# A change to a kernel

A Trainium2 kernel in raw Bass. Each change is traced through the code before it is run; then its result is given, and at the end why.

## The inputs

From the reference program:

~~~python
D_MODEL = 1024
BATCH = 1
SEQ = 512
DEPTH = 2
N_META = 16
EPS = 1e-6
ROPE_THETA = 10000.0
Q_BLOCK = 128
N_BRANCHES = 3
POOL_WINDOWS = (2, 4, 8, 16)
N_POOL_GROUPS = 4
C_A = D_MODEL
POOL_GROUP_DIM = C_A // N_POOL_GROUPS
RWKV_HEAD_DIM = 64
C_B = D_MODEL
RWKV_HEADS = C_B // RWKV_HEAD_DIM
RWKV_DECAY_RANK = 64
RWKV_A_RANK = 64
RWKV_GATE_RANK = 128
RWKV_VRES_RANK = 32
RWKV_GN_EPS = 64e-5
DSA_HEADS = 16
DSA_NOPE_DIM = 64
DSA_ROPE_DIM = 32
DSA_V_DIM = 64
C_C = DSA_HEADS * DSA_V_DIM
DSA_Q_RANK = 256
DSA_KV_RANK = 128
IDX_HEADS = 8
IDX_DIM = 64
IDX_ROPE_DIM = 32
MAX_TOPK = 256
N_GROUPS = 4
EXPERTS_PER_GROUP = 4
N_EXPERTS = N_GROUPS * EXPERTS_PER_GROUP
EXPERT_TOPK = 2
EXPERT_HIDDEN = 256
C_SHIFT = 3 * C_B + RWKV_DECAY_RANK + RWKV_A_RANK + RWKV_GATE_RANK
C_DSA_IN = DSA_Q_RANK + DSA_KV_RANK + DSA_ROPE_DIM + IDX_DIM + IDX_HEADS
C_IN = N_BRANCHES * D_MODEL + C_A + C_SHIFT + C_DSA_IN
kernel_name = 'hybrid_pool_rwkv7_dsa_hiermoe'
~~~

The reference program's inputs, by name, type and shape:

~~~text
x: float32 [1, 512, 1024]
meta_tokens: float32 [16, 1024]
norm_mix: float32 [2, 1024]
w_in: float32 [2, 1024, 7912]
mu_shift: float32 [2, 3328]
pool_w: float32 [2, 4, 256, 256]
pool_scale: float32 [2, 1024]
rwkv_w0: float32 [2, 1024]
rwkv_w2: float32 [2, 64, 1024]
rwkv_a0: float32 [2, 1024]
rwkv_a2: float32 [2, 64, 1024]
rwkv_g2: float32 [2, 128, 1024]
rwkv_k_k: float32 [2, 1024]
rwkv_k_a: float32 [2, 1024]
rwkv_r_k: float32 [2, 16, 64]
rwkv_ln_w: float32 [2, 1024]
rwkv_ln_b: float32 [2, 1024]
vres_w_down: float32 [1, 1024, 32]
vres_mu: float32 [1, 32]
vres_v0: float32 [1, 1024]
vres_v2: float32 [1, 32, 1024]
mla_q_norm: float32 [2, 256]
mla_kv_norm: float32 [2, 128]
mla_w_uq: float32 [2, 256, 1536]
mla_w_uk: float32 [2, 16, 128, 64]
mla_w_uv: float32 [2, 16, 128, 64]
idx_w_q: float32 [2, 256, 512]
idx_k_norm_w: float32 [2, 64]
idx_k_norm_b: float32 [2, 64]
w_proj_a: float32 [2, 1024, 1024]
w_proj_b: float32 [2, 1024, 1024]
w_proj_c: float32 [2, 1024, 1024]
w_out: float32 [2, 1024, 1024]
norm_ffn: float32 [2, 1024]
router_w_group: float32 [2, 1024, 4]
router_b_group: float32 [2, 4]
router_w_expert: float32 [2, 1024, 16]
router_b_expert: float32 [2, 16]
expert_w1: float32 [2, 16, 1024, 256]
expert_w3: float32 [2, 16, 1024, 256]
expert_w2: float32 [2, 16, 256, 1024]
norm_final: float32 [1024]
~~~

## The kernel

This version passes the check below. Parts that the changes do not touch are left out, as marked.

~~~python
import numpy as np
import concourse.bass as bass
from concourse import mybir
from contextlib import ExitStack
D, SEQ, N_META, DEPTH = 1024, 512, 16, 2
T = SEQ + N_META
P = 128
KD = D // P
HALF = T // 2
CH = 96
NCH = -(-T // CH)
TP = NCH * CH
RT = T // NCH
NPAIR = 8
RING = 4
EPS = 1e-6
GN_EPS = 64e-5
TOPK = min(256, SEQ // 4)
LEVELS = [2, 4, 8, 16, 32, 64]
NEG_CAUSAL, TAKEN, NEG_BIAS = -3.0e38, -3.2e38, -1.0e30
IDX_SCALE = 8 ** -0.5 * 64 ** -0.5
ATT_SCALE = (64 + 32) ** -0.5
POOL_WINDOWS = (2, 4, 8, 16)
ROUNDS = {"lowrank": 1, "pairs": 8, "merge_b": 4, "pool": 3, "merge_a": 4, "dsa_in": 2, "heads": 2,
          "merge_c": 4, "out": 2, "moe": 24}
FIRST, _n = {}, 0
for _k, _v in ROUNDS.items():
# ... lines 28 to 50 left out
class Steps:
    def __init__(self, sem, names):
        self.sem, self.names, self.next = sem, list(names), 0
        self.place = {n: i for i, n in enumerate(self.names)}
    def inc(self, name):
        assert self.names[self.next] == name, (self.names[self.next], name)
        self.next = (self.next + 1) % len(self.names)
        return self.sem
    def at(self, turn, name):
        return (turn + 1) * len(self.names) + self.place[name] + 1
    def before(self, turn, name):
        return turn * len(self.names) + self.place[name] + 1
def trunk_program(nc, x_t, consts, params, stream, out_t):
# ... lines 64 to 69 left out
    with ctx:
        def sb(name, shape):
            return ctx.enter_context(nc.sbuf_tensor(name, shape, f32))
        def sem(name):
            return ctx.enter_context(nc.semaphore(name))
# ... lines 75 to 79 left out
        ring = sb("ring", [P, RING, KD * P])
# ... lines 81 to 83 left out
        ps = ctx.enter_context(nc.psum_tensor("ps", [P, 8, 512], f32))
# ... lines 85 to 87 left out
        ident, ones, headones, perm, cos, sin = map(c, ("ident", "ones", "headones", "perm", "cos", "sin"))
        def pc(name, j=0, rows=P):
            o, n = PARAMS[name]
            return par[0:rows, ds(o + j, 1)] if not isinstance(j, int) else par[0:rows, o + j:o + j + 1]
# ... lines 92 to 104 left out
        def acc(bank, rows=slice(0, P)):
            return ps[rows, bank:bank + 2, 0:HALF]
        def two(ap):
            return ap.rearrange("p (a b) -> p a b", a=2)
# ... lines 109 to 115 left out
        def alone(eng):
            eng.sem_inc(passed[eng.engine.name], 1)
        phase_of = {"pe": 0, "dve": 0, "act": 0, "pool": 0}
        def next_phase(eng, me, layer):
# ... lines 120 to 126 left out
            alone(eng)
        norm_pe = Steps(sem("norm_pe"), ["sum"])
        norm_act = Steps(sem("norm_act"), ["sq0", "sq1", "sq2", "sq3", "sq4", "sq5", "sq6", "sq7", "sqrt"])
        norm_dve = Steps(sem("norm_dve"), ["mean"])
# ... lines 131 to 139 stand in the diff
                        + ["mean", "var"])
        pair_act = Steps(sem("pair_act"), ["tb", "tk", "tv"] + [f"t{lv}_{x}" for lv in LEVELS for x in range(3)]
                         + [f"{s}{i}" for i in range(NCH) for s in ("u", "o")] + ["sq", "std"])
        pair_dve = Steps(sem("pair_dve"), ["bonus"] + [f"gram{i}" for i in range(NCH)] + [f"one{x}" for x in range(3)]
                         + [f"nm{lv}_{x}" for lv in LEVELS for x in range(3)]
# ... lines 145 to 151 stand in the diff
        pool_pe = Steps(sem("pool_pe"), [f"p{j}" for j in range(8)] + [f"y{j}" for j in range(8)])
        pool_act = Steps(sem("pool_act"), [f"p{j}" for j in range(8)] + [f"y{j}" for j in range(8)])
        pool_dve = Steps(sem("pool_dve"), [f"p{j}" for j in range(8)])
        lat_pe = Steps(sem("lat_pe"), ["cq0", "cq1", "ckv", "kidx", "kr", "qsum", "kvsum", "mean", "var", "kperm",
                                       "rperm", "q0", "q1", "q2", "q3", "qp0", "qp1", "qp2", "qp3", "w"])
        lat_act = Steps(sem("lat_act"), ["cq0", "cq1", "ckv", "kidx", "kr", "sq", "std", "var", "std2",
# ... lines 158 to 200 left out
        lr_wa, lr_g, lr_v = t(T), t(T), t(T)
        raw_r, raw_k, raw_v = t(T + 1), t(T + 1), t(T + 1)
        pr, pk, pv = t(T), t(T), t(TP)
        tz, ta, tv, pg, pg_now = t(T), t(T), t(T), t(T), t(T)
        sqk, cum, kk, kh, bonus = t(T), t(T), t(T), t(T), t(T)
        G, Gi, Gx, vfb = t(T), t(T), t(T), t(T)
        ar = t(2, TP)
        bb, kb_ = t(TP), t(TP)
        arh = t(4, TP)
# ... lines 210 to 213 left out
        half_w0, half_a0, half_v0 = t(8), t(8), t(8)
# ... lines 215 to 217 left out
        inv_t = area_m(2 * NCH, CH, rows=CH)
        inv = area_m(2 * NCH, CH, rows=CH)
        lv_a = area_m(2 * NCH, CH, rows=CH)
        lv_as = [lv_a[:, 4 * x:4 * x + 4, :] for x in range(3)]
        lv_ts = [lv_t[:, 4 * x:4 * x + 4, :] for x in range(3)]
# ... lines 223 to 272 left out
        def _(pe):
            mm = nc.tensor.matmul
# ... lines 275 to 289 left out
            def let_go():
                pe.drain().then_inc(w_free[used.pop()], 1)
# ... lines 292 to 299 left out
            def halves(lhsT, rhs, bank, rows=slice(0, P), start=True, stop=True):
                for hf in range(2):
                    last = mm(ps[rows, bank + hf, 0:HALF], lhsT, rhs[:, hf * HALF:(hf + 1) * HALF],
                              start=start, stop=stop)
                return last
            def norm(turn, n=KD):
# ... lines 306 to 310 left out
            with pe.Fori(0, DEPTH) as l:
# ... lines 312 to 317 left out
                project(2, rnd, u, 4, low_pe.inc("vres"))
                release(3, rnd)
                next_phase(pe, "pe", l)
                def prepare(turn, rnd, first, last):
# ... lines 322 to 329 stand in the diff
                                pe.wait_ge(A.sem, A.at(turn, free))
                            halves(ring[rw, 0, n * P:(n + 1) * P], src[rw, :], b).then_inc(prep_pe.inc(name), 1)
                            if n == 3:
# ... lines 333 to 344 stand in the diff
                        if kb == 7:
                            mm_.then_inc(prep_pe.inc(name), 1)
# ... lines 347 to 353 stand in the diff
                    def act_did(name):
                        pe.wait_ge(A.sem, A.at(it, name))
                    def dve_did(name):
# ... lines 357 to 368 stand in the diff
                        else:
                            dve_did("bonus" if i == 3 else f"gram{i - 4}")
                        b = 2 * ((i + 1) % 4)
                        cc = slice(i * CH, (i + 1) * CH)
                        for hd in range(2):
                            a_r = arh[:, 2 * hd:2 * hd + 2, cc]
                            mm(ps[0:CH, b + hd, 0:2 * CH], bb[:, cc], a_r, start=True, stop=True)
# ... lines 376 to 408 stand in the diff
                        dve_did(f"nm{LEVELS[-1]}_2" if i == 0 else f"s{i - 1}")
                        mm(ps[0:CH, 0, 0:P], ar[:, 0, cc], state, start=True, stop=False, skip_group_check=True)
                        for hd in range(2):
# ... lines 412 to 424 stand in the diff
                        tr = tile_rows(i)
                        c2 = slice(i * CH, i * CH + tr)
                        mm(ps[:, 2, 0:tr], state, ar[:, 1, c2], start=True, stop=False, skip_group_check=True)
                        for hd in range(2):
                            rw = slice(64 * hd, 64 * hd + 64)
                            mm(ps[rw, 2, 0:tr], us[0:CH, rw], gr[:, 2 * i + hd, CH:CH + tr],
                               start=False, stop=False, skip_group_check=True)
                            last = mm(ps[rw, 2, 0:tr], tmv[:, rw], gr[:, 2 * i + hd, 3 * CH:3 * CH + tr],
                                      start=False, stop=True, skip_group_check=True)
                        last.then_inc(S.inc(f"o{i}"), 1)
                        if i < NCH - 1:
# ... lines 436 to 453 stand in the diff
                pair(NPAIR - 1, False)
                next_phase(pe, "pe", l)
                def merge(phase, k):
                    with pe.Fori(0, 4) as q:
                        it, rnd = l * 12 + 4 * k + q, rnd0 + FIRST[phase] + q
                        for n in range(2):
                            pe.wait_ge(merge_dve.sem, merge_dve.before(it, f"m{n}"))
# ... lines 461 to 488 left out
                def act_did(name):
                    pe.wait_ge(A.sem, A.at(l, name))
                def dve_did(name):
                    pe.wait_ge(V.sem, V.at(l, name))
# ... lines 493 to 550 left out
                    def act_did(name):
                        pe.wait_ge(A.sem, A.at(it, name))
                    def dve_did(name):
                        pe.wait_ge(V.sem, V.at(it, name))
# ... lines 555 to 664 left out
        def _(act):
# ... lines 666 to 670 left out
            def norm(turn):
# ... lines 672 to 675 left out
            with act.Fori(0, DEPTH) as l:
# ... lines 677 to 679 left out
                for name, dst, b in (("wa", raw_r, 0), ("g", raw_k, 2), ("vres", raw_v, 4)):
                    act.wait_ge(low_pe.sem, low_pe.at(l, name))
                    A_(two(dst[:, 1:]), acc(b), ACT.Copy).then_inc(low_act.inc(name), 1)
                act.wait_ge(low_dve.sem, low_dve.at(l, "shift"))
                A_(lr_wa[0:64, :], lr_wa[0:64, :], ACT.Tanh)
                A_(lr_g, lr_g, ACT.Tanh, scale=0.5).then_inc(low_act.inc("tanh"), 1)
                next_phase(act, "act", l)
                def evacuate(turn, q, *names):
# ... lines 688 to 702 stand in the diff
                    A_(G, cum, ACT.Exp)
                    A_(Gi, cum, ACT.Exp, scale=-1.0)
                    A_(Gx, Gx, ACT.Exp).then_inc(prep_act.inc("G"), 1)
                def key_squares(turn):
                    act.wait_ge(prep_dve.sem, prep_dve.at(turn, "kk"))
                    A_(sqk, kk, ACT.Square).then_inc(prep_act.inc("sq"), 1)
# ... lines 709 to 716 stand in the diff
                    def pe_did(name):
                        act.wait_ge(E.sem, E.at(it, name))
                    for k, (name, b) in enumerate((("tb", 2), ("tk", 4), ("tv", 6))):
                        pe_did(name)
# ... lines 721 to 730 stand in the diff
                            pe_did(f"d{i - 1}")
                        A_(us[0:CH, :], ps[0:CH, 1, 0:P], ACT.Copy).then_inc(S.inc(f"u{i}"), 1)
# ... lines 733 to 758 stand in the diff
                next_phase(act, "act", l)
                def merge(k):
                    with act.Fori(0, 4) as q:
                        it = l * 12 + 4 * k + q
                        for n in range(2):
                            act.wait_ge(merge_dve.sem, merge_dve.before(it, f"m{n}"))
# ... lines 765 to 780 left out
                def pe_did(name):
                    act.wait_ge(lat_pe.sem, lat_pe.at(l, name))
                def dve_did(name):
                    act.wait_ge(lat_dve.sem, lat_dve.at(l, name))
# ... lines 785 to 818 left out
                with act.Fori(0, 2) as q:
                    it = l * 2 + q
                    S = att_act
                    def pe_did(name):
                        act.wait_ge(att_pe.sem, att_pe.at(it, name))
                    def dve_did(name):
                        act.wait_ge(att_dve.sem, att_dve.at(it, name))
                    for hd in range(8):
# ... lines 827 to 836 left out
                        for step in range(NCH + 2):
                            if step < NCH:
# ... lines 839 to 841 left out
                                A_(es[0:tr, k, 0:wd], es[0:tr, k, 0:wd], ACT.Exp, bias=mx[0:tr, k:k + 1],
                                   scale=ATT_SCALE, accum_out=rs[0:tr, k:k + 1]).then_inc(S.inc(f"e{i}_{hd}"), 1)
# ... lines 844 to 852 left out
                            if step >= 2:
                                i = step - 2
                                b, tr = 5 + 2 * (i % 2), tile_rows(i)
                                rw = slice(64 * z, 64 * z + 64)
# ... lines 857 to 872 left out
                with act.Fori(0, 4) as g:
# ... lines 874 to 877 left out
                    with act.Fori(0, 4) as e:
                        it = gi * 4 + e
                        for n in range(2):
                            act.wait_ge(exp_pe.sem, exp_pe.at(it, f"a{n}"))
                            act.wait_ge(exp_dve.sem, exp_dve.before(it, f"h{n}"))
                            A_(two(e_tanh[:, n, :]), acc(4 * n), ACT.Tanh, scale=0.5).then_inc(exp_act.inc(f"t{n}"), 1)
                next_phase(act, "act", l)
# ... lines 885 to 891 stand in the diff
            for q in range(NPAIR):
                pool.dma_start(v_first[q], vfb).then_inc(vf_out, 16)
            pool.wait_ge(loaded, 16 * (KD + 1))
            pool.wait_ge(vf_out, 16 * NPAIR)
# ... lines 896 to 903 stand in the diff
                                   ).then_inc(vf_out, 16)
                    if more:
                        pool.wait_ge(vf_out, 16 * (NPAIR + 1) + 16 * it)
                        alone(pool)
                        pool.dma_start(vfb, v_first[ds(q + 1, 1)].rearrange("a p b -> p (a b)")).then_inc(vf_in, 16)
                    for n, lv in enumerate(LEVELS):
                        o = CONSTS["level"][0] + (n + 1) * CH
                        mask = cst[0:CH, o:o + CH].rearrange("p (a b) -> p a b", a=1).to_broadcast([CH, 4, CH])
                        for x in range(3):
                            if n == 0:
                                pool.wait_ge(pair_dve.sem, pair_dve.at(it, f"gram{2 * x + 1}"))
                            else:
# ... lines 916 to 924 stand in the diff
                for _ in range(N_PHASES - 2):
                    next_phase(pool, "pool", l)
        @block.vector
        def _(dve):
            V = nc.vector
            for S in DVE_STEPS:
                dve.sem_inc(S.sem, len(S.names))
            dve.wait_ge(loaded, 16 * (KD + 1))
            dve.wait_ge(zeroed, 1)
            def norm(turn, gains):
# ... lines 935 to 947 left out
            def shift(dst, raw, mu, tmp):
                V.tensor_tensor(tmp, raw[:, 0:T], raw[:, 1:T + 1], ALU.subtract)
                dve.drain()
                return V.scalar_tensor_tensor(dst, tmp, mu, raw[:, 1:T + 1], ALU.mult, ALU.add)
            with dve.Fori(0, DEPTH) as l:
# ... lines 953 to 966 left out
                dve.wait_ge(low_act.sem, low_act.at(l, "vres"))
# ... lines 968 to 971 left out
                P_ = prep_dve
                def decay(turn):
                    dve.wait_ge(prep_act.sem, prep_act.at(turn, "z"))
                    rate = -0.5 * float(np.exp(-0.5))
                    V.tensor_scalar(tz, tz, rate, rate, ALU.mult, ALU.add)
                    dve.drain()
                    V.tensor_tensor_scan(cum, c("reset"), tz, 0.0, ALU.mult, ALU.add)
                    dve.drain()
                    V.tensor_tensor(Gx, cum, tz, ALU.subtract).then_inc(P_.inc("c"), 1)
                def sigmoids(turn):
                    dve.wait_ge(prep_act.sem, prep_act.at(turn, "vres"))
                    V.tensor_scalar(ta, ta, 0.5, 0.5, ALU.mult, ALU.add)
# ... lines 984 to 1005 stand in the diff
                    dve.drain()
                    V.scalar_tensor_tensor(tmp, tmp, pc("later"), tv, ALU.mult, ALU.mult)
                    dve.drain()
                    V.tensor_tensor(v, v, tmp, ALU.add)
                    dve.drain()
                    V.tensor_tensor(tv, v, vfb, ALU.subtract)
# ... lines 1012 to 1035 stand in the diff
                    def pe_did(name):
                        dve.wait_ge(pair_pe.sem, pair_pe.at(it, name))
                    def act_did(name):
                        dve.wait_ge(pair_act.sem, pair_act.at(it, name))
                    V.memset(state, 0.0)
                    V.tensor_copy(gend.rearrange("p (a b) -> p a b", b=1),
                                  G[:, 0:(NCH - 1) * CH].rearrange("p (a b) -> p a b", b=CH)[:, :, CH - 1:CH])
                    V.tensor_copy(pg_now, pg)
                    pe_did("bonus")
                    V.tensor_tensor(two(bonus), acc(0), two(pv[:, 0:T]), ALU.mult).then_inc(S.inc("bonus"), 1)
                    gmask = c("grams", CH).rearrange("p (a b) -> p a b", a=1).to_broadcast([CH, 2, 4 * CH])
                    low1 = c("low1", CH).rearrange("p (a b) -> p a b", a=1).to_broadcast([CH, 2, CH])
                    for i in range(NCH):
                        pe_did(f"gram{i}")
                        b = 2 * ((i + 1) % 4)
                        V.tensor_tensor(gr[:, 2 * i:2 * i + 2, :], ps[0:CH, b:b + 2, 0:4 * CH], gmask, ALU.mult)
                        V.tensor_tensor(inv[:, 2 * i:2 * i + 2, :], ps[0:CH, b:b + 2, 4 * CH:5 * CH], low1, ALU.mult)
                        dve.drain().then_inc(S.inc(f"gram{i}"), 1)
                    o = CONSTS["level"][0]
                    lv1 = cst[0:CH, o:o + CH].rearrange("p (a b) -> p a b", a=1).to_broadcast([CH, 4, CH])
                    i96 = ident[0:CH, 0:CH].rearrange("p (a b) -> p a b", a=1).to_broadcast([CH, 4, CH])
                    for x in range(3):
# ... lines 1058 to 1061 left out
                        V.tensor_tensor(it4, it4, i96, ALU.add)
                        dve.drain().then_inc(S.inc(f"one{x}"), 1)
# ... lines 1064 to 1096 stand in the diff
                    V.reciprocal(otmp, otmp)
                    dve.drain()
                    V.tensor_tensor(pairs_o, pairs_o, otmp, ALU.mult)
                    dve.drain()
                    V.tensor_scalar(pairs_o, pairs_o, pc("ln_w", q), pc("ln_b", q), ALU.mult, ALU.add)
                    dve.drain()
                    V.tensor_tensor(pairs_o, pairs_o, bonus, ALU.add)
# ... lines 1104 to 1112 stand in the diff
                V.memset(arh, 0.0)
                dve.drain()
                first = l * NPAIR
                decay(first)
# ... lines 1117 to 1125 stand in the diff
                next_phase(dve, "dve", l)
                def merge(k):
                    with dve.Fori(0, 4) as q:
                        it = l * 12 + 4 * k + q
                        for n in range(2):
# ... lines 1131 to 1135 left out
                            dst = m[:, ds(2 * q + n, 1), :].rearrange("p a b -> p (a b)")
                            if k == 0:
                                last = V.tensor_scalar(dst, g_tmp[:, n, :], 0.5, None, ALU.mult)
                            else:
                                last = V.scalar_tensor_tensor(dst, g_tmp[:, n, :], 0.5, dst, ALU.mult, ALU.add)
# ... lines 1141 to 1144 left out
                for j in range(8):
                    w = POOL_WINDOWS[j // 2]
                    dve.wait_ge(pool_act.sem, pool_act.at(l, f"p{j}"))
                    src, k = p_raw[:, j % 2, :], 1
                    bufs = [p_a, p_b]
                    while k < w:
                        dst = bufs[0]
# ... lines 1152 to 1154 left out
                        src, k = dst, 2 * k
                        bufs.reverse()
                    dst = bufs[0]
# ... lines 1158 to 1165 left out
                def pe_did(name):
                    dve.wait_ge(lat_pe.sem, lat_pe.at(l, name))
                def act_did(name):
                    dve.wait_ge(lat_act.sem, lat_act.at(l, name))
# ... lines 1170 to 1187 left out
                V.tensor_scalar(two(l_tmp), acc(6), 1.0 / 64, EPS, ALU.mult, ALU.add).then_inc(S.inc("var"), 1)
# ... lines 1189 to 1206 left out
                for n, (i, hd) in enumerate(IDX):
# ... lines 1208 to 1212 left out
                    else:
                        last = V.scalar_tensor_tensor(sc, relu_b[0:tr, z, 0:wd], wtok[0:tr, i, hd:hd + 1], sc,
# ... lines 1215 to 1234 left out
                    def pe_did(name):
                        dve.wait_ge(att_pe.sem, att_pe.at(it, name))
                    def act_did(name):
                        dve.wait_ge(att_act.sem, att_act.at(it, name))
# ... lines 1239 to 1389 left out
    inv = np.float32(10000.0) ** (-np.arange(0, 32, 2, dtype=np.float32) / np.float32(32))
# ... lines 1391 to 1450 left out
        for mat, row, col in mats:
# ... lines 1452 to 1454 left out
        wi, lv = w["w_in"][l], max(l - 1, 0)
# ... lines 1456 to 1535 left out
~~~

## The check

Each version is built for the chip and then run in the instruction-level simulator with its race detector on. The run must end, and the outputs must be finite and agree with the reference within bounds. A version can fail by a data race, a semaphore race, a deadlock, NaN or inf, wrong values, a read of memory that it has not written, or a refusal by the build. The simulator fills memory that was never written with NaN and refuses most reads of bytes that still belong to an earlier tile.

## Change 1, to the kernel above

~~~diff
--- before.py
+++ after.py
@@ -131,9 +131,10 @@
         low_pe = Steps(sem("low_pe"), ["wa", "g", "vres"])
         low_act = Steps(sem("low_act"), ["wa", "g", "vres", "tanh"])
         low_dve = Steps(sem("low_dve"), ["shift"])
-        prep_pe = Steps(sem("prep_pe"), ["z", "a", "g", "vres", "r", "k", "v", "kk"])
-        prep_act = Steps(sem("prep_act"), ["z", "a", "g", "vres", "r", "G", "k", "v", "sq", "norm", "heads"])
-        prep_dve = Steps(sem("prep_dve"), ["c", "kk", "rkk", "v", "kkmax", "ab", "rbk"])
+        prep_pe = Steps(sem("prep_pe"), ["z", "a", "g", "vres", "r", "k", "kk", "v"])
+        prep_act = Steps(sem("prep_act"), ["z", "a", "g", "vres", "G", "r", "k", "sq", "norm", "v"])
+        prep_dve = Steps(sem("prep_dve"), ["c", "r", "kk", "rkk", "kkmax", "a", "rbk", "v"])
+        prep_pool = Steps(sem("prep_pool"), ["r"])
         pair_pe = Steps(sem("pair_pe"), ["tb", "tk", "tv", "bonus"] + [f"gram{i}" for i in range(NCH)]
                         + [f"{s}{lv}_{x}" for lv in LEVELS for s in ("t", "nm") for x in range(3)]
                         + [f"{s}{i}" for i in range(NCH) for s in "xuod" if (s, i) != ("d", NCH - 1)]
@@ -145,7 +146,7 @@
                          + [f"{s}{i}" for i in range(NCH) for s in "xs" if (s, i) != ("s", NCH - 1)]
                          + ["cen", "var", "y"])
         vf_in, vf_out = sem("vf_in"), sem("vf_out")
-        pair_pool = Steps(sem("pair_pool"), [f"lv{lv}_{x}" for lv in LEVELS for x in range(3)])
+        pair_pool = Steps(sem("pair_pool"), ["ar"] + [f"lv{lv}_{x}" for lv in LEVELS for x in range(3)])
         merge_pe = Steps(sem("merge_pe"), ["p0", "g0", "p1", "g1"])
         merge_act = Steps(sem("merge_act"), ["g0", "g1"])
         merge_dve = Steps(sem("merge_dve"), ["m0", "m1"])
@@ -322,8 +323,8 @@
                     A = prep_act
                     for n in range(first, last):
                         if n < 4:
-                            name, rw, src, b, free = (("z", slice(0, 64), lr_wa, 4, None), ("a", slice(64, 128), lr_wa, 6, None),
-                                                      ("g", slice(0, P), lr_g, 4, "z"), ("vres", slice(0, 32), lr_v, 6, "a"))[n]
+                            name, rw, src, b, free = (("z", slice(0, 64), lr_wa, 6, None), ("a", slice(64, 128), lr_wa, 6, "z"),
+                                                      ("g", slice(0, P), lr_g, 6, "a"), ("vres", slice(0, 32), lr_v, 6, "g"))[n]
                             if n == 0:
                                 tile(0, rnd)
                             if free:
@@ -333,12 +334,12 @@
                                 used.append(0)
                             continue
                         k, kb = (n - 4) // 8, (n - 4) % 8
-                        name, b, free = (("r", 4, "g"), ("k", 6, "vres"), ("v", 4, "r"))[k]
+                        name, free = (("r", "vres"), ("k", "r"), ("v", "k"))[k]
                         if kb == 0:
                             pe.wait_ge(A.sem, A.at(turn, free))
                             tile(1 + k, rnd)
                         for hf in range(2):
-                            mm_ = mm(ps[:, b + hf, 0:HALF], ring[:, 1 + k, kb * P:(kb + 1) * P],
+                            mm_ = mm(ps[:, 6 + hf, 0:HALF], ring[:, 1 + k, kb * P:(kb + 1) * P],
                                      u[:, kb, hf * HALF:(hf + 1) * HALF], start=kb == 0, stop=kb == 7)
                             if kb == 0 and used:
                                 mm_.then_inc(w_free[used.pop()], 1)
@@ -347,7 +348,7 @@
                             used.append(1 + k)
                 def key_norm(turn):
                     pe.wait_ge(prep_act.sem, prep_act.at(turn, "sq"))
-                    halves(headones, sqk, 6).then_inc(prep_pe.inc("kk"), 1)
+                    halves(headones, sqk, 4).then_inc(prep_pe.inc("kk"), 1)
                 def pair(q, more):
                     it, rnd = l * NPAIR + q, rnd0 + FIRST["pairs"] + q
                     S, A, V = pair_pe, pair_act, pair_dve
@@ -357,12 +358,14 @@
                         pe.wait_ge(V.sem, V.at(it, name))
                     pe.wait_ge(prep_dve.sem, prep_dve.at(it, "rbk"))
                     for name, src, bank in (("tb", bb, 2), ("tk", kb_, 4), ("tv", pv, 6)):
+                        if name == "tv":
+                            pe.wait_ge(prep_dve.sem, prep_dve.at(it, "v"))
                         for i in range(NCH):
                             last = nc.tensor.transpose(ps[0:CH, bank + i // 4, (i % 4) * P:(i % 4 + 1) * P],
                                                        src[:, i * CH:(i + 1) * CH], ident)
                         last.then_inc(S.inc(name), 1)
                     halves(headones, tz, 0).then_inc(S.inc("bonus"), 1)
-                    pe.wait_ge(prep_act.sem, prep_act.at(it, "heads"))
+                    pe.wait_ge(prep_pool.sem, prep_pool.at(it, "r"))
                     for i in range(NCH):
                         if i < 3:
                             act_did(("tb", "tk", "tv")[i])
@@ -376,33 +379,37 @@
                             mm(ps[0:CH, b + hd, 2 * CH:4 * CH], kb_[:, cc], a_r, start=True, stop=True)
                             last = mm(ps[0:CH, b + hd, 4 * CH:5 * CH], arh[:, 2 * hd, cc], bb[:, cc], start=True, stop=True)
                         last.then_inc(S.inc(f"gram{i}"), 1)
+                    gap_units = [0, 1, 2, 3, 4, 8, 12, 12, 16, 20, 20, 20, 20]
+                    def fill(upto, first):
+                        if more:
+                            prepare(it + 1, rnd + 1, first, upto)
                     for n, lv in enumerate(LEVELS):
                         for x in range(3):
                             pe.wait_ge(pair_pool.sem, pair_pool.at(it, f"lv{lv}_{x}"))
-                            if n == 0:
-                                dve_did(f"one{x}")
-                            else:
-                                dve_did(f"nm{LEVELS[n - 1]}_{2 if x == 0 else x}")
+                            dve_did(f"one{x}" if n == 0 else f"nm{LEVELS[n - 1]}_{x}")
+                            if x == 2:
+                                act_did(f"t{lv}_0")
                             for k in range(4):
-                                last = mm(ps[0:CH, x, k * CH:(k + 1) * CH], lv_as[x][:, k, :],
+                                last = mm(ps[0:CH, x % 2, k * CH:(k + 1) * CH], lv_as[x][:, k, :],
                                           inv[:, 4 * x + k, :], start=True, stop=True)
                             last.then_inc(S.inc(f"t{lv}_{x}"), 1)
+                        fill(gap_units[2 * n + 1], gap_units[2 * n])
                         for x in range(3):
                             act_did(f"t{lv}_{x}")
-                            if x == 2:
-                                dve_did(f"nm{lv}_0")
+                            if x != 1:
+                                if x == 2:
+                                    dve_did(f"nm{lv}_0")
+                                elif n > 0:
+                                    dve_did(f"nm{LEVELS[n - 1]}_2")
                             for k in range(4):
-                                last = mm(ps[0:CH, 3 + x % 2, k * CH:(k + 1) * CH], lv_ts[x][:, k, :],
+                                last = mm(ps[0:CH, 2 + x % 2, k * CH:(k + 1) * CH], lv_ts[x][:, k, :],
                                           inv_t[:, 4 * x + k, :], start=True, stop=True)
                             if lv != LEVELS[-1]:
                                 for k in range(4):
-                                    last = mm(ps[0:CH, 5 + x % 2, k * CH:(k + 1) * CH], inv_t[:, 4 * x + k, :],
+                                    last = mm(ps[0:CH, 4 + x % 2, k * CH:(k + 1) * CH], inv_t[:, 4 * x + k, :],
                                               lv_ts[x][:, k, :], start=True, stop=True)
                             last.then_inc(S.inc(f"nm{lv}_{x}"), 1)
-                    until = [1, 2, 3, 4, 6, 8, 10, 11, 12, 14, 16, 18, 20, 22, 24, 26, 27, 28]
-                    def fill(gap):
-                        if more:
-                            prepare(it + 1, rnd + 1, until[gap - 1] if gap else 0, until[gap])
+                        fill(gap_units[2 * n + 2], gap_units[2 * n + 1])
                     for i in range(NCH):
                         cc = slice(i * CH, (i + 1) * CH)
                         tmv = tm[:, 2, i * P:(i + 1) * P]
@@ -412,13 +419,15 @@
                             last = mm(ps[0:CH, 0, 64 * hd:64 * hd + 64], gr[:, 2 * i + hd, 2 * CH:3 * CH],
                                       tmv[:, 64 * hd:64 * hd + 64], start=False, stop=hd == 1, skip_group_check=True)
                         last.then_inc(S.inc(f"x{i}"), 1)
-                        fill(3 * i)
+                        if i == 0 and more:
+                            key_norm(it + 1)
+                        elif i < NCH - 1:
+                            fill(20 + 2 * i, 18 + 2 * i)
                         dve_did(f"x{i}")
                         for hd in range(2):
                             last = mm(ps[0:CH, 1, 64 * hd:64 * hd + 64], inv_t[:, 2 * i + hd, :],
                                       xs[0:CH, 64 * hd:64 * hd + 64], start=True, stop=True)
                         last.then_inc(S.inc(f"u{i}"), 1)
-                        fill(3 * i + 1)
                         act_did(f"u{i}")
                         if i >= 1:
                             act_did(f"o{i - 1}")
@@ -436,18 +445,16 @@
                             mm(ps[:, 3, 0:P], tm[:, 0, i * P:(i + 1) * P], us[0:CH, :], start=True, stop=False)
                             mm(ps[:, 3, 0:P], tm[:, 1, i * P:(i + 1) * P], tmv, start=False, stop=True
                                ).then_inc(S.inc(f"d{i}"), 1)
-                        fill(3 * i + 2)
                     act_did(f"o{NCH - 1}")
                     halves(headones, pairs_o, 0).then_inc(S.inc("mean"), 1)
                     if more:
-                        key_norm(it + 1)
+                        let_go()
                     act_did("sq")
                     halves(headones, otmp, 2).then_inc(S.inc("var"), 1)
-                    if more:
-                        let_go()
                 rnd = rnd0 + FIRST["pairs"]
-                prepare(l * NPAIR, rnd, 0, 28)
+                prepare(l * NPAIR, rnd, 0, 20)
                 key_norm(l * NPAIR)
+                prepare(l * NPAIR, rnd, 20, 28)
                 let_go()
                 with pe.Fori(0, NPAIR - 1) as q:
                     pair(q, True)
@@ -688,15 +695,14 @@
                     for name in names:
                         act.wait_ge(prep_pe.sem, prep_pe.at(turn, name))
                         if name == "z":
-                            last = A_(two(tz), acc(4), ACT.Tanh, bias=col(half_w0, q), scale=0.5)
+                            last = A_(two(tz), acc(6), ACT.Tanh, bias=col(half_w0, q), scale=0.5)
                         elif name == "a":
                             last = A_(two(ta), acc(6), ACT.Tanh, bias=col(half_a0, q), scale=0.5)
                         elif name == "vres":
                             last = A_(two(tv), acc(6), ACT.Tanh, bias=col(half_v0, q), scale=0.5)
                         else:
-                            dst, b = {"g": (pg, 4), "r": (raw_r[:, 1:], 4), "k": (raw_k[:, 1:], 6),
-                                      "v": (raw_v[:, 1:], 4)}[name]
-                            last = A_(two(dst), acc(b), ACT.Copy)
+                            dst = {"g": pg, "r": raw_r[:, 1:], "k": raw_k[:, 1:], "v": raw_v[:, 1:]}[name]
+                            last = A_(two(dst), acc(6), ACT.Copy)
                         last.then_inc(prep_act.inc(name), 1)
                 def decays(turn):
                     act.wait_ge(prep_dve.sem, prep_dve.at(turn, "c"))
@@ -709,8 +715,6 @@
                 def key_norm(turn):
                     act.wait_ge(prep_dve.sem, prep_dve.at(turn, "kkmax"))
                     A_(sqk, sqk, ACT.Sqrt).then_inc(prep_act.inc("norm"), 1)
-                    act.wait_ge(prep_dve.sem, prep_dve.at(turn, "ab"))
-                    A_(arh[64:128, 2:4, 0:T], ar[64:128, :, 0:T], ACT.Copy).then_inc(prep_act.inc("heads"), 1)
                 def pair(q, more):
                     it = l * NPAIR + q
                     S, E, V = pair_act, pair_pe, pair_dve
@@ -721,10 +725,18 @@
                         A_(tm[:, k, 0:4 * P], ps[0:CH, b, 0:4 * P], ACT.Copy)
                         A_(tm[:, k, 4 * P:6 * P], ps[0:CH, b + 1, 0:2 * P], ACT.Copy).then_inc(S.inc(name), 1)
                     for lv in LEVELS:
+                        if more:
+                            evacuate(it + 1, q + 1, *{4: ("a",), 8: ("vres",)}.get(lv, ()))
                         for x in range(3):
                             pe_did(f"t{lv}_{x}")
-                            A_(lv_ts[x], ps[0:CH, x, 0:4 * CH].rearrange("p (a b) -> p a b", a=4), ACT.Copy
+                            A_(lv_ts[x], ps[0:CH, x % 2, 0:4 * CH].rearrange("p (a b) -> p a b", a=4), ACT.Copy
                                ).then_inc(S.inc(f"t{lv}_{x}"), 1)
+                        if more:
+                            if lv == 8:
+                                decays(it + 1)
+                            evacuate(it + 1, q + 1, *{2: ("z",), 4: ("g",), 16: ("r",), 32: ("k",)}.get(lv, ()))
+                    if more:
+                        key_squares(it + 1)
                     for i in range(NCH):
                         pe_did(f"u{i}")
                         if i >= 1:
@@ -733,26 +745,22 @@
                         pe_did(f"o{i}")
                         tr = tile_rows(i)
                         A_(pairs_o[:, i * CH:i * CH + tr], ps[:, 2, 0:tr], ACT.Copy).then_inc(S.inc(f"o{i}"), 1)
-                        if more and i == 3:
-                            decays(it + 1)
-                        elif more:
-                            evacuate(it + 1, q + 1, *{0: ("z", "a", "g"), 1: ("vres",), 2: ("r",), 4: ("k",),
-                                                      5: ("v",)}[i])
-                    if more:
-                        key_squares(it + 1)
+                        if more and i == 1:
+                            key_norm(it + 1)
+                        if more and i == NCH - 2:
+                            evacuate(it + 1, q + 1, "v")
                     act.wait_ge(V.sem, V.at(it, "cen"))
                     A_(otmp, pairs_o, ACT.Square).then_inc(S.inc("sq"), 1)
                     act.wait_ge(V.sem, V.at(it, "var"))
                     A_(otmp, otmp, ACT.Sqrt).then_inc(S.inc("std"), 1)
-                    if more:
-                        key_norm(it + 1)
                 def col(ap, q):
                     return ap[:, q:q + 1] if isinstance(q, int) else ap[:, ds(q, 1)]
-                evacuate(l * NPAIR, 0, "z", "a", "g", "vres", "r")
+                evacuate(l * NPAIR, 0, "z", "a", "g", "vres")
                 decays(l * NPAIR)
-                evacuate(l * NPAIR, 0, "k", "v")
+                evacuate(l * NPAIR, 0, "r", "k")
                 key_squares(l * NPAIR)
                 key_norm(l * NPAIR)
+                evacuate(l * NPAIR, 0, "v")
                 with act.Fori(0, NPAIR - 1) as q:
                     pair(q, True)
                 pair(NPAIR - 1, False)
@@ -885,7 +893,8 @@
             norm(DEPTH * 2)
         @block.gpsimd
         def _(pool):
-            pool.sem_inc(pair_pool.sem, len(pair_pool.names))
+            for S in (prep_pool, pair_pool):
+                pool.sem_inc(S.sem, len(S.names))
             pool.memset(vfb, 0.0)
             pool.drain().then_inc(zeroed, 1)
             pool.wait_ge(zeroed, 1)
@@ -896,8 +905,22 @@
             with pool.Fori(0, DEPTH) as l:
                 for _ in range(2):
                     next_phase(pool, "pool", l)
+                def receptance(turn):
+                    pool.drain()
+                    pool.wait_ge(prep_act.sem, prep_act.at(turn, "G"))
+                    pool.wait_ge(prep_dve.sem, prep_dve.at(turn, "r"))
+                    nc.gpsimd.tensor_tensor(arh[0:64, 1, 0:T], pr[0:64, :], G[0:64, :], ALU.mult)
+                    nc.gpsimd.tensor_tensor(arh[64:128, 3, 0:T], pr[64:128, :], G[64:128, :], ALU.mult)
+                    pool.drain().then_inc(prep_pool.inc("r"), 1)
                 def pair(q, more):
                     it = l * NPAIR + q
+                    pool.drain()
+                    pool.wait_ge(pair_pe.sem, pair_pe.before(it, f"o{NCH - 1}"))
+                    pool.wait_ge(prep_dve.sem, prep_dve.at(it, "a"))
+                    alone(pool)
+                    nc.gpsimd.tensor_copy(ar[0:64, :, :], arh[0:64, 0:2, :])
+                    nc.gpsimd.tensor_copy(ar[64:128, :, :], arh[64:128, 2:4, :])
+                    pool.drain().then_inc(pair_pool.inc("ar"), 1)
                     pool.wait_ge(prep_dve.sem, prep_dve.at(it, "v"))
                     alone(pool)
                     pool.dma_start(v_first[ds(q, 1)].rearrange("a p b -> p (a b)") if more else v_first[q], vfb
@@ -916,9 +939,12 @@
                                 pool.wait_ge(pair_pe.sem, pair_pe.at(it, f"t{LEVELS[n - 1]}_{x}"))
                             nc.gpsimd.tensor_tensor(lv_as[x], gr[:, 4 * x:4 * x + 4, 0:CH], mask, ALU.mult
                                                     ).then_inc(pair_pool.inc(f"lv{lv}_{x}"), 1)
+                    if more:
+                        receptance(it + 1)
                 pool.wait_ge(vf_out, 16 * NPAIR + 16 * NPAIR * l)
                 alone(pool)
                 pool.dma_start(vfb, v_first[0]).then_inc(vf_in, 16)
+                receptance(l * NPAIR)
                 with pool.Fori(0, NPAIR - 1) as q:
                     pair(q, True)
                 pair(NPAIR - 1, False)
@@ -984,22 +1010,44 @@
                     V.tensor_scalar(tv, tv, 0.5, 0.5, ALU.mult, ALU.add)
                 def receptance(turn, q):
                     dve.wait_ge(prep_act.sem, prep_act.at(turn, "r"))
-                    shift(pr, raw_r, pc("mu_r", q), kh)
+                    shift(pr, raw_r, pc("mu_r", q), kh).then_inc(P_.inc("r"), 1)
                 def keys_of(turn, q):
                     dve.drain()
                     dve.wait_ge(prep_act.sem, prep_act.at(turn, "k"))
                     shift(pk, raw_k, pc("mu_k", q), kh)
                     dve.drain()
                     V.tensor_scalar(kk, pk, pc("k_k", q), None, ALU.mult).then_inc(P_.inc("kk"), 1)
+                def decayed_keys(turn, q):
                     V.tensor_scalar(kh, ta, -1.0, pc("k_a", q), ALU.add, ALU.mult)
                     dve.drain()
                     V.scalar_tensor_tensor(kh, kh, 1.0, pk, ALU.add, ALU.mult)
                     dve.drain()
+                def bonus_terms(turn, q):
                     V.scalar_tensor_tensor(tz, pr, pc("r_k", q), kh, ALU.mult, ALU.mult).then_inc(P_.inc("rkk"), 1)
-                def values(turn, q):
+                    dve.wait_ge(prep_pe.sem, prep_pe.at(turn, "kk"))
+                    V.tensor_scalar(two(sqk), acc(4), 1e-24, None, ALU.max).then_inc(P_.inc("kkmax"), 1)
+                def unit_keys(turn, q):
+                    dve.wait_ge(prep_act.sem, prep_act.at(turn, "norm"))
+                    V.reciprocal(sqk, sqk)
+                    dve.drain()
+                    V.tensor_tensor(kk, kk, sqk, ALU.mult)
+                    dve.drain()
+                def abar(turn, q):
+                    V.scalar_tensor_tensor(arh[0:64, 0, 0:T], kk[0:64, :], -1.0, Gx[0:64, :], ALU.mult, ALU.mult)
+                    V.scalar_tensor_tensor(arh[64:128, 2, 0:T], kk[64:128, :], -1.0, Gx[64:128, :], ALU.mult,
+                                           ALU.mult)
+                    dve.drain().then_inc(P_.inc("a"), 1)
+                def bbar_kbar(turn, q):
+                    V.tensor_tensor(kk, kk, ta, ALU.mult)
+                    V.tensor_tensor(kb_[:, 0:T], kh, Gi, ALU.mult)
+                    dve.drain()
+                    V.tensor_tensor(bb[:, 0:T], kk, Gi, ALU.mult)
+                    dve.drain().then_inc(P_.inc("rbk"), 1)
+                def shifted_values(turn, q):
                     dve.wait_ge(prep_act.sem, prep_act.at(turn, "v"))
+                    shift(pv[:, 0:T], raw_v, pc("mu_v", q), pk)
+                def values(turn):
                     v, tmp = pv[:, 0:T], raw_v[:, 1:T + 1]
-                    shift(v, raw_v, pc("mu_v", q), pk)
                     dve.drain()
                     dve.wait_ge(vf_in, 16 * (turn + 1))
                     V.tensor_tensor(tmp, vfb, v, ALU.subtract)
@@ -1012,24 +1060,7 @@
                     dve.drain()
                     V.scalar_tensor_tensor(vfb, tv, pc("first"), vfb, ALU.mult, ALU.add)
                     dve.drain().then_inc(P_.inc("v"), 1)
-                def key_square_sums(turn):
-                    dve.wait_ge(prep_pe.sem, prep_pe.at(turn, "kk"))
-                    V.tensor_scalar(two(sqk), acc(6), 1e-24, None, ALU.max).then_inc(P_.inc("kkmax"), 1)
-                def chunk_inputs(turn):
-                    dve.wait_ge(prep_act.sem, prep_act.at(turn, "norm"))
-                    V.reciprocal(sqk, sqk)
-                    dve.drain()
-                    V.tensor_tensor(kk, kk, sqk, ALU.mult)
-                    V.tensor_tensor(ar[:, 1, 0:T], pr, G, ALU.mult)
-                    dve.drain()
-                    V.scalar_tensor_tensor(ar[:, 0, 0:T], kk, -1.0, Gx, ALU.mult, ALU.mult)
-                    dve.drain().then_inc(P_.inc("ab"), 1)
-                    V.tensor_tensor(kk, kk, ta, ALU.mult)
-                    V.tensor_copy(arh[0:64, 0:2, 0:T], ar[0:64, :, 0:T])
-                    dve.drain()
-                    V.tensor_tensor(bb[:, 0:T], kk, Gi, ALU.mult)
-                    V.tensor_tensor(kb_[:, 0:T], kh, Gi, ALU.mult)
-                    dve.drain().then_inc(P_.inc("rbk"), 1)
+                CHUNK_PARTS = (decayed_keys, bonus_terms, unit_keys, abar, bbar_kbar, shifted_values)
                 def pair(q, more):
                     it = l * NPAIR + q
                     S = pair_dve
@@ -1064,33 +1095,34 @@
                     for lv in LEVELS:
                         for x in range(3):
                             pe_did(f"nm{lv}_{x}")
-                            for dst, b in ((inv_t, 3 + x % 2), (inv, 5 + x % 2))[0:1 if lv == LEVELS[-1] else 2]:
+                            for dst, b in ((inv_t, 2 + x % 2), (inv, 4 + x % 2))[0:1 if lv == LEVELS[-1] else 2]:
                                 V.tensor_tensor(dst[:, 4 * x:4 * x + 4, :], dst[:, 4 * x:4 * x + 4, :],
                                                 ps[0:CH, b, 0:4 * CH].rearrange("p (a b) -> p a b", a=4), ALU.add)
                             dve.drain().then_inc(S.inc(f"nm{lv}_{x}"), 1)
+                        if more and lv == 2:
+                            decay(it + 1)
+                        if more and lv == 8:
+                            sigmoids(it + 1)
+                        if more and lv == 16:
+                            receptance(it + 1, q + 1)
+                        if more and lv == 32:
+                            keys_of(it + 1, q + 1)
                     for i in range(NCH):
                         pe_did(f"x{i}")
                         V.tensor_copy(xs[0:CH, :], ps[0:CH, 0, 0:P]).then_inc(S.inc(f"x{i}"), 1)
+                        if more:
+                            CHUNK_PARTS[i](it + 1, q + 1)
                         if i < NCH - 1:
                             pe_did(f"d{i}")
                             V.tensor_tensor(state, state, ps[:, 3, 0:P], ALU.add)
                             dve.drain()
                             V.scalar_tensor_tensor(state, state, gend[:, i:i + 1], headones, ALU.mult,
                                                    ALU.mult).then_inc(S.inc(f"s{i}"), 1)
-                        if more and i == 1:
-                            decay(it + 1)
-                        if more and i == 2:
-                            sigmoids(it + 1)
-                        if more and i == 3:
-                            receptance(it + 1, q + 1)
-                    if more:
-                        keys_of(it + 1, q + 1)
                     pe_did("mean")
                     V.scalar_tensor_tensor(two(pairs_o), acc(0), -1.0 / 64, two(pairs_o), ALU.mult, ALU.add
                                            ).then_inc(S.inc("cen"), 1)
                     if more:
-                        values(it + 1, q + 1)
-                        key_square_sums(it + 1)
+                        values(it + 1)
                     pe_did("var")
                     V.tensor_scalar(two(otmp), acc(2), 1.0 / 64, GN_EPS, ALU.mult, ALU.add).then_inc(S.inc("var"), 1)
                     act_did("std")
@@ -1104,9 +1136,6 @@
                     dve.drain()
                     y_q = y[:, q, :] if isinstance(q, int) else y[:, ds(q, 1), :].rearrange("p a b -> p (a b)")
                     V.tensor_tensor(y_q, pairs_o, pg_now, ALU.mult).then_inc(S.inc("y"), 1)
-                    if more:
-                        chunk_inputs(it + 1)
-                V.memset(ar[:, :, T:TP], 0.0)
                 V.memset(bb[:, T:TP], 0.0)
                 V.memset(kb_[:, T:TP], 0.0)
                 V.memset(pv[:, T:TP], 0.0)
@@ -1117,9 +1146,10 @@
                 sigmoids(first)
                 receptance(first, 0)
                 keys_of(first, 0)
-                values(first, 0)
-                key_square_sums(first)
-                chunk_inputs(first)
+                dve.drain()
+                for part in CHUNK_PARTS:
+                    part(first, 0)
+                values(first)
                 with dve.Fori(0, NPAIR - 1) as q:
                     pair(q, True)
                 pair(NPAIR - 1, False)
~~~

### Trace

1. Hunks in order, without judgement.
 - Steps lists: `prep_pe`, `prep_act`, `prep_dve` are reordered, and `heads` and `ab` go. `prep_pool` ["r"] is new, and `pair_pool` gains a leading "ar".
 - PE `prepare`: every projection goes to banks 6-7, with frees z, a, g, vres, r, k chained.
 - PE `key_norm`: bank 6 becomes 4.
 - PE `pair` head: `rbk` is still awaited, `tv` also waits for prep "v", and the grams wait for `prep_pool` "r".
 - PE levels: t in banks 0-1, nm in 2-3 and 4-5, with fills from `gap_units`.
 - PE chunks: `key_norm` at i=0, v units at i=1..4, `let_go` before `sq`. The layer prologue is split 20 + 8.
 - ACT: evacuations read bank 6 and move into the level loop. The `heads` copy goes.
 - Pool: `receptance` writes arh planes 1 and 3, and `pair` copies arh to ar.
 - DVE: `chunk_inputs` goes, and six `CHUNK_PARTS` are run in the six chunk trips. The ar padding memset goes.

2. Do the fills cover 28 units in the order of `inc`? `fill(upto, first)` with n=0 gives units 0 and 1. n=1 gives 2 and 3. n=2 gives 4-7 and 8-11. n=3 gives none and 12-15, n=4 gives 16-19, and n=5 gives none. In the chunks `fill(20 + 2 * i, 18 + 2 * i)` gives 20-21 at i=1, up to 26-27 at i=4. The increments are z, a, g, vres, r (unit 11), k (unit 19), kk, v (unit 27), equal to `prep_pe`.

3. Does ACT match `prep_act`? lv2 gives z, lv4 gives a then g, lv8 gives vres then G, lv16 gives r and lv32 gives k. Then come sq, norm at i=1 and v at i=4. The list is the same. DVE gives c after lv2, r after lv16, kk after lv32, then rkk and kkmax (i=1), a (i=3), rbk (i=4), and v from `values` after "cen". The list is the same.

4. Does a cycle of waits arise? DVE i=1 needs prep_pe kk, issued by PE right after x0. That needs ACT "sq", which ACT does before u0 once DVE has finished `keys_of` after lv32. DVE i=2 needs norm, which ACT does after o1. ACT's norm needs kkmax, given at DVE i=1 before s1, and PE's d1 needs none of these. DVE i=5 needs ACT v, done after o4, whose unit 27 was issued before u4. No cycle follows.

5. Banks within the levels. t x=2 reuses bank 0 after `act_did(f"t{lv}_0")`. nm x=2 reuses 2 and 4 after `dve_did(f"nm{lv}_0")`, and the next level's x=0 waits for `nm..._2`. x=1 reuses 3 and 5, and its t step has waited for the previous nm_1. Unit 0 writes 6-7 after `one2`, which DVE gives after all the grams, so the gram2 read of 6-7 is over. `key_norm` writes 4-5 after x0, which waited for nm64_2 and so follows the nm32 reads. These close.

6. Operands of the pool work. Receptance reads G and pr after prep_act "G" and prep_dve "r", and writes arh planes 1 and 3, both in SBUF, so GpSimd may touch them. The previous turn's gram readers of arh are done, because pool has passed waits on `gram` and on later levels. The copy into ar waits for prep "a" and for `pair_pe.before(it, "o5")`, the last reader of ar. The Trainium skill's GPSIMD page says consecutive Pool instructions do not order the cores, but `pool.drain()` stands between. PE reads ar at x0 after the `lv` increments, which follow "ar". The padding of ar comes from arh, zeroed by `V.memset(arh, 0.0)` and drained before P_ "a".

7. Early overwrites by the next turn. pr is rewritten after lv16, past pool's receptance of this turn. G is rewritten at lv8, after `gend` was copied. pg is rewritten at lv4, after `pg_now`. bb and kb_ are rewritten at i=4, after their transposes and grams. pv is rewritten at i=5, after "tv" and the bonus product. ta is rewritten at lv4, after `bbar_kbar` of the present turn. These close.

8. The moved `rbk` also used to release something. Formerly `chunk_inputs(it + 1)` ran after "y" on DVE, so `pe.wait_ge(prep_dve.sem, prep_dve.at(it, "rbk"))` at a pair's head implied that all DVE reads of the previous pair were finished. Now `bbar_kbar` gives it at i=4. What protects banks 2-3 across pairs?
 - The end of pair q on PE: `act_did("sq")`, then `halves(headones, otmp, 2).then_inc(S.inc("var"), 1)` writes banks 2 and 3.
 - The next PE step is the following trip's wait for rbk of turn it+1. Its value is (it+2)*8 + 6 + 1. For it=0 that is 23, reached at DVE i=4 of pair 0. The wait has already been met.
 - Then `nc.tensor.transpose(ps[0:CH, bank + i // 4, ...])` with bank=2 writes bank 2 for i=0..3 and bank 3 for i=4,5.
 - DVE in pair 0: after "cen" it runs `values(it + 1)`, a chain of dependent ops with drains, then `pe_did("var")` and `V.tensor_scalar(two(otmp), acc(2), ...)`, reading banks 2-3.

9. Can another wait close it? The new wait for prep "v" is only in `if name == "tv"`, after the tb and tk transposes, and "v" itself precedes the DVE read of acc(2) anyway. The ACT wait "sq" depends on "cen", which is earlier still. `let_go` is a PE drain and says nothing of DVE. `pe.Fori` is a per-engine loop with no printed wait on DVE. The printed head of `pair` has only the rbk wait before tb. Nothing orders the DVE read of var against the tb writes.

10. Extent. DVE reads columns 0-263 on all partitions; the transposes write partitions 0-95 of columns 0-511 in bank 2 and 0-255 in bank 3. The bytes overlap. The Trainium skill's PSUM page says that engines on one bank and quadrant at once collide, without arbitration. ACT's "sq" can complete while DVE is still in `values`, so PE may even overwrite var before DVE reads it.

11. Other cross-pair banks. tk in 4-5 follows kkmax, which precedes rbk. tv in 6-7 follows prep "v". bonus in 0-1 follows "cen", because PE's var waited for ACT "sq". Only 2-3 is uncovered.

12. Weighing. Orders of increments, fills and pool writes hold. The certain fault is the missing order between DVE's read of var (acc(2)) in pair q and PE's tb transposes in pair q+1, first at q=0 to q=1 of layer 0. The corrupted variance could also give wrong values, but the race comes first. The forecast is a data race on PSUM banks 2-3.

Verdict before the run: it fails with a data race (chance of passing: 4 in 100).

### Result

The version was refused by the build.

~~~text
AssertionError: Valid range for Sqrt on the Scalar Engine is [0.0, 3.32306998946229e35], got -0.00025779125
~~~

## Trying a fix

Steps 8 and 9: the `Sqrt` fed from `acc(2)` received -0.00025779125. Since `GN_EPS` is 0.00064, that needs a bank value near -0.0575, impossible for a mean of squares but possible for transposed `bb`. The repair must order "tb" after the previous DVE "var".

~~~diff
--- before.py
+++ after.py
@@ -357,4 +357,5 @@
                     def dve_did(name):
                         pe.wait_ge(V.sem, V.at(it, name))
+                    pe.wait_ge(V.sem, V.before(it, "var"))
                     pe.wait_ge(prep_dve.sem, prep_dve.at(it, "rbk"))
                     for name, src, bank in (("tb", bb, 2), ("tk", kb_, 4), ("tv", pv, 6)):
~~~

`V.before(it, "var")` is the previous turn's count, attached to the DVE instruction that reads banks 2 and 3, so no transpose can overwrite them earlier. Turn 0 is met by the opening increment. No cycle arises: DVE's var needs PE's var, already issued, and prep "v" was awaited before "tv" anyway. The main risk is a second fault among the moved parts, hidden because this assertion stopped the run. Chance of passing: 85 in 100.

The patched version failed with a data race.

~~~text
RaceCondition: Single-core race (core 0)
WRITE(scratch) without proper synchronization with prior op READ(scratch) which is DVE instruction #164, but this WRITE is only synchronized with DVE instructions through #163.
Prior Instruction I-7516 : DVE TensorTensor out=[dt.float32@y_set:R[DVE_tmp_7521][[4224, 128], [1, 528]]] in=[dt.float32@scratch_set+25280:[[26400, 128], [1, 528]], dt.float32@scratch_set+6915:[[26400, 128], [1, 528]]] op=AluOpType.mult  update:S[pair_dve]++1
Current Instruction I-7148 : DVE TensorCopy out=[dt.float32@scratch_set+6915:[[26400, 128], [1, 528]]] in=[dt.float32@scratch_set+6387:[[26400, 128], [1, 528]]] 
~~~

### A second try, on top of the first

The first fault is gone: the `Sqrt` assertion no longer shows. A second one that it hid now appears. The prior DVE instruction is `V.tensor_tensor(y_q, pairs_o, pg_now, ALU.mult)`, reading `scratch_set+6915`; the current one writes that same address from +6387, so it is `V.tensor_copy(pg_now, pg)` of the next trip. The copy is ordered only through instruction #163, while the reader is #164. Before the change, `chunk_inputs(it + 1)` stood between them with its `dve.drain()` calls. The change moved those parts into the chunk trips, so "y" is now followed at once by the next pair's head, which has no drain. The repair must finish "y" before the copy. A drain at the head of `pair` covers the looped trips and the last pair, and guards the writes of `state` and `gend` too.

~~~diff
--- before.py
+++ after.py
@@ -1070,4 +1070,5 @@
                     def act_did(name):
                         dve.wait_ge(pair_act.sem, pair_act.at(it, name))
+                    dve.drain()
                     V.memset(state, 0.0)
                     V.tensor_copy(gend.rearrange("p (a b) -> p a b", b=1),
~~~

The drain completes the read of `pg_now` before the copy starts, in the loop and for the last pair. It adds no increment and waits only for DVE's earlier work, so no count shifts and no cycle arises. The other moved parts were recounted: each reuse of `kh`, `kk`, `pk`, `sqk` or `state` has a drain or a cross-engine wait before it. A third hidden race, perhaps at the layer boundary, remains possible. Chance of passing: 84 in 100.

The patched version passed the check.

The run confirms the wait on "var" and the drain together; no run tested the drain without the wait, and the patched version was not run on a chip. The patch cures both faults for the check. Whether a chip would meet the second one is not shown: `V.memset(state, 0.0)` and the copy into `gend` stand between "y" and the copy into `pg_now` on the same engine. It gives up the overlap of the tb and tk transposes with DVE's `values` and var read, though tk never touches banks 2-3. Try 1's "mean of squares" is false: `acc(2)` holds sums, scaled afterwards by `1.0 / 64`.

## Why change 1 failed

The rule is from the code: another engine's later write to a bank and quadrant must be ordered after its last read there, for example by a wait on the reader, on a later compute instruction or drain of its engine, or on something that waited for one of these, and an operand buffer needs its last read finished before it is rewritten, on one engine too. The second half is the check's race rule, as its second message shows. Before the change `chunk_inputs(it + 1)`, after "y", served both: its `rbk` came after the variance read, and its drains stood before `pg_now` was rewritten.

The build refuses this version, so no program exists and nothing reaches a chip.

The trace in hindsight. Steps 8 to 11 hold in their counts: `rbk` for turn 1 is 2*8 + 6 + 1 = 23, and on partitions 0-95 the transposes overlap the columns that DVE reads, 0-263 in bank 2 and 0-255 in bank 3. Step 12 went wrong with "the race comes first". It assumed that the missing order would be reported as a race before the damaged data was used.

Step 10 had said that PE "may even overwrite var before DVE reads it". One instruction further stands `A_(otmp, otmp, ACT.Sqrt)`. Entries of `bb` carry both signs, and GN_EPS = 64e-5 lifts x/64 above zero only when x is greater than -0.04096, so a negative Sqrt operand was readable from the code.

Step 1 says that the evacuations move into the level loop; that of "v" stays in the chunk loop, at i=4, as steps 3 and 4 have it. The trace missed the second fault. Step 7 placed the rewrite of pg after `pg_now` was copied, but did not ask what separates that copy from the previous trip's "y". The patched version needed a wait or an explicit drain there.

To carry over. When a semaphore increment is moved earlier than the last read of a PSUM bank it used to cover, recheck the next trip's writes to that bank. Then follow the overwritten bytes to their next consumer, since a Sqrt with a range check may report the missing order before a race report does. When a block is moved out from between two instructions, check also which of its drains kept them apart.
